# A change to a kernel

A Trainium2 kernel in raw Bass. Each change is traced through the code before it is run; then its result is given, and at the end why.

## The inputs

From the reference program:

~~~python
D_MODEL = 1024
BATCH = 1
SEQ = 512
DEPTH = 1
HEAD_DIM = 64
DIL_GROUPS = ((128, 1), (512, 4), (2048, 16))
DIL_HEADS_PER_GROUP = 4
N_DIL_HEADS = DIL_HEADS_PER_GROUP * len(DIL_GROUPS)
N_SB_HEADS = 8
DIL_WIDTH = N_DIL_HEADS * HEAD_DIM
DIL_OUT_WIDTH = DIL_HEADS_PER_GROUP * HEAD_DIM
SB_WIDTH = N_SB_HEADS * HEAD_DIM
D_FF = 4 * D_MODEL
BLOCK = 128
RMS_EPS = 1e-6
NEG_INF = -1e30
IN_COLS = 3 * DIL_WIDTH + 3 * SB_WIDTH + 2 * D_MODEL
SPLITS = (DIL_WIDTH, 2 * DIL_WIDTH, 3 * DIL_WIDTH,
          3 * DIL_WIDTH + SB_WIDTH, 3 * DIL_WIDTH + 2 * SB_WIDTH, 3 * DIL_WIDTH + 3 * SB_WIDTH,
          3 * DIL_WIDTH + 3 * SB_WIDTH + D_MODEL)
CHUNK = 64
N_META = 16
EPS = 1e-6
POOL_WIDTH = 512
POOL_GROUPS = 4
POOL_GROUP_DIM = POOL_WIDTH // POOL_GROUPS
POOL_WINDOWS = (2, 4, 8, 16)
GLA_HEADS = 4
GLA_DK = 64
GLA_DV = 128
GLA_KEY = GLA_HEADS * GLA_DK
GLA_VAL = GLA_HEADS * GLA_DV
GLA_GATE_RANK = 16
GLA_TAU = 16.0
D_FF_2 = 4 * D_MODEL
def setup_inputs(seed=0):
    out = dict(first_inputs(seed))
    for name, value in second_inputs(seed + 1).items():
        if name != "x":
            out[name + "_2"] = value
    return out
def setup_inputs(seed=0):
    import zlib
    import numpy as np
    out = dict(_drawn_inputs(seed))
    spreads = {}
    factors = {'norm_mix_g': 4.122,
     'b_gate': 8.0,
     'b_gate_2': 3.797,
     'gla_norm_2': 4.107,
     'norm_mlp_g': 4.287}
    for name, (base, spread) in spreads.items():
        noise = np.random.default_rng([zlib.crc32(name.encode()), seed]).standard_normal(out[name].shape)
        drawn = base * np.exp(spread * noise) if base else spread * noise
        out[name] = __import__('jax').numpy.asarray(drawn.astype(out[name].dtype))
    for name, factor in factors.items():
        out[name] = (out[name] * factor).astype(out[name].dtype)
    return out
~~~

## The kernel

This version passes the check below. Parts that the changes do not touch are left out, as marked.

~~~python
from contextlib import ExitStack
import concourse.bass as bass
from concourse import mybir
F32 = mybir.dt.float32
F32R = mybir.dt.float32r
I32 = mybir.dt.int32
BF16 = mybir.dt.bfloat16
U32 = mybir.dt.uint32
ALU = mybir.AluOpType
ACT = mybir.ActivationFunctionType
AX_X = mybir.AxisListType.X
P = 128
DM = 1024
KT = DM // P
S1 = 512
META = 16
S2 = META + S1
ONE, ALL, REAL = 1, 2, 3
HALF2 = S2 // 2
DH = 64
# ... lines 21 to 25 left out
HB = 256
# ... lines 27 to 31 left out
CH, NCH = 64, 9
# ... lines 33 to 36 left out
LEVELS = (64, 32, 16, 8, 4, 2)
# ... lines 38 to 40 left out
T_QKV_A, T_GATE_A, T_QKV_B, T_GATE_B, T_UP_A, T_UP_B, T_OUT, T_MLP = 0, 18, 26, 38, 46, 54, 62, 70
# ... lines 42 to 55 left out
def make_loads():
    loads, t = [], 0
    def add(name, at, kt, slabs):
        nonlocal t
        loads.append((name, at, kt, slabs, t))
# ... lines 61 to 65 left out
    def rows(name, base):
# ... lines 67 to 69 left out
    rows("w_in_rows", 14 * P)
    wide("w_in", 3 * DIL_W + 3 * SB_W, 8)
    wide("w_in", 3 * DIL_W, 8)
    rows("w_in_rows", 3 * DIL_W + 8 * P)
# ... lines 74 to 141 left out
def build(nc, d):
# ... lines 143 to 148 left out
    def weight_view(name, at, kt, cols):
        if name == "pool_mix":
            return d["w_pool_mix_2"][0].rearrange("g c e -> c g e")
        if name in ("mlp_out", "mlp_out_2"):
            c, i = at
            w = d["w_mlp_out" if name == "mlp_out" else "w_ff2_2"][0]
            return w[c * DM:(c + 1) * DM, i * 256:(i + 1) * 256].rearrange("(k p) n -> p k n", p=P)
        if name == "w_in_rows":
            i, col = at
# ... lines 158 to 161 left out
        return w[:, at:at + cols].rearrange("(k p) n -> p k n", p=P)
    ctx = ExitStack()
    with ctx:
# ... lines 165 to 173 left out
        F = sb("F", [P, 2, S2])
        SQ = sb("SQ", [P, 2, META + S2])
        SS, RS = sb("SS", [P, S2]), sb("RS", [P, S2])
        RS1 = SS[:, 0:S1]
        ident, ones = sb("ident", [P, P]), sb("ones", [P, P], F32R)
# ... lines 179 to 201 left out
        ps = ctx.enter_context(nc.psum_tensor("ps", [P, 8, 512], F32))
        def region(at, *shape):
# ... lines 204 to 206 left out
            assert at + n <= AR, (at, shape)
            v = arena[:, at:at + n]
# ... lines 209 to 223 left out
        Sg = [F[:, :, :].rearrange("p a b -> p (a b)"), SQ[:, :, :].rearrange("p a b -> p (a b)")]
        Vs = [SQ[:, :, :].rearrange("p a b -> p (a b)")[:, 0:DM].rearrange("p (c x) -> p c x", c=4),
              F[:, :, :].rearrange("p a b -> p (a b)")[:, 0:DM].rearrange("p (c x) -> p c x", c=4)]
        PTb = [region(13072, 2, 512), region(14096, 2, 512)]
# ... lines 228 to 297 left out
        sb_scores, sb_rest, sb_take, sb_scan, sb_probs = (
            sem("sb_scores"), sem("sb_rest"), sem("sb_take"), sem("sb_scan"), sem("sb_probs"))
        newest_ready = sem("newest_ready")
        qk_hi, qk_lo = sem("qk_hi"), sem("qk_lo")
        sb_pt_psum, sb_pt_copied, sb_pv = sem("sb_pt_psum"), sem("sb_pt_copied"), sem("sb_pv")
# ... lines 303 to 341 left out
        def parity_rows(r):
            return slice(CH - CH * r, 2 * CH - CH * r)
# ... lines 344 to 368 left out
        def sums_split(norm):
            buf = (BB if norm in (0, 3) else AA)[:, :, :, :].rearrange("p a k n -> p (a k n)")
            at = 0 if norm == 0 else 4 * 7 * HB
            return buf[:, at:at + S1], buf[:, at + S1:at + 2 * S1]
# ... lines 373 to 427 left out
            return ps[:, 2 + a // 2, a % 2 * 256:a % 2 * 256 + 256] if value_start(t) == T_V_A else ps[:, 4 + a, :]
        def value_blocks(w, t):
            return w[:, t % 2, :].rearrange("p (k n) -> p k n", k=4 if value_start(t) == T_V_A else 2)
        def raw_slab(t):
            p, half, kt, n = slab[t]
            if value_start(t) is not None:
                return raw[:, p % 2, half * DM:(half + 1) * DM].rearrange("p (k n) -> p k n", k=KT)
            return raw_half(p % 2, half, kt, n)
        def lr_slab(col):
            return w_slab(wh, T2_LR % 2, KT)[:, :, col:col + 16]
        def first_raw(q):
            return raw[:, 0, q * S1:(q + 1) * S1].rearrange("p (k t n) -> p t k n", k=2, t=2)
        def first_weights(w, q):
            return w[:, :, q * 256:(q + 1) * 256].rearrange("p t (k n) -> p t k n", k=2)
        def w_slab(w, slot, kt):
            return w[:, slot, 0:kt * P].rearrange("p (k n) -> p k n", k=kt)
        def by_block(ap):
            return ap.rearrange("p (n c r) -> p n r c", n=4, c=4)
        def by_class(ap):
            return ap.rearrange("p (c i) -> p i c", c=4)
        def oa_bank(k):
            return 7 - k % 2
        def oT_view(k):
            return ps[:, oa_bank(k), 0:2 * P].rearrange("p (a c r) -> p a c r", a=2, c=4)
        def oa_view(t, n):
            return t[:, 0:2, n * P:(n + 1) * P].rearrange("p a (r c) -> p a c r", c=4)
        def dil_unit(u):
            n, jp = 3 - u // 2, u % 2
            nb, w = 1 if n == 0 else 2, 32 * (n + 1)
            return n, jp, nb, w, nb * P
        def qk_high(i):
            return (Bh if i < 4 else Bl)[:, 2 + i % 4, 0:S1]
        def qk_plain(i):
            return qb[:, i, :] if i < 4 else kb[:, i - 4, :]
        def sb_unit(w):
            n, hp = 3 - w // 4, w % 4
# ... lines 464 to 469 stand in the diff
            return 7 - n % 2
        def level_ref(y):
            l, j = y // 2, y % 2
            c0 = 1 if l < len(LEVELS) else 0
            b = LEVELS[l] if l < len(LEVELS) else CH
            at = b // 2 - 1 if l < len(LEVELS) else CH - 1
            v = bS[:, j, c0 * CH:(c0 + 8) * CH].rearrange("p (a b) -> p a b", b=b)
            return v, v[:, :, at:at + 1].to_broadcast([P, S1 // b, b]), b
        U_DIAG, U_END, U_START = 2 * len(LEVELS), 2 * len(LEVELS) + 2, 2 * len(LEVELS) + 4
        def exp_no(y):
            return y if y < U_DIAG else y - 2
        NORMED, HIDDEN = {ONE: (Bh, Bl), REAL: (Ah, Al)}, {ONE: (Ah, Al), REAL: (Bh, Bl)}
        MLPS = {ONE: (T_MLP, N_HID, first_mlp), REAL: (T2_MLP, N2_HID, second_mlp)}
        block = ctx.enter_context(nc.Block())
        @block.sync
        def _(sp):
            def load_x(i):
                at = slice(i * 256, (i + 1) * 256)
                sp.dma_start(xnat[:, :, at], d["x"][0].rearrange("(a p) d -> p a d", p=P)[:, :, at])\
                  .then_inc(x_in[i], 16)
            def params():
                row = 0
                for name, n in (("norm_mlp_g", 8), ("norm_final_g", 8), ("norm_mix_2", 8),
                                ("norm_ffn_2", 8), ("norm_final_2", 8), ("b_gate", 16), ("b_gate_2", 2),
                                ("pool_scale_2", 4), ("gla_norm_2", 4)):
                    v = d[name] if len(d[name].shape) == 1 else d[name][0]
                    sp.dma_start(vrow[row:row + n, :], v.rearrange("(a b) -> a b", b=P)).then_inc(params_in, 16)
                    row += n
                sp.dma_start(mnat[0:META, :], d["meta_tokens_2"]).then_inc(params_in, 16)
                for i in range(2):
                    sp.dma_start(wgu[16 * i:16 * i + 16, :], d["w_gate_up_2"][0]).then_inc(params_in, 16)
            def load(p):
                name, at, kt, n, t = loads[p]
                if p >= 2:
                    sp.wait_ge(lo_ready, loads[p - 2][4] + loads[p - 2][3])
                view = weight_view(name, at, kt, n * P)
# ... lines 506 to 563 left out
        def _(pool):
# ... lines 565 to 570 left out
            after(pool.memset(ident[:, :], 0.0))
            pool.memset(ones[:, :].bitcast(F32), 1.0).then_inc(consts_ready, 1)
            pool.affine_select(out=ident[:, :], in_=ident[:, :], compare_op=ALU.not_equal, fill=1.0, base=0,
# ... lines 574 to 583 left out
            for c in range(4):
                rows = slice(32 * c, 32 * c + 32)
                pool.iota(DI0[rows, :], pattern=[[-1, 256]], base=P + c, channel_multiplier=4).then_inc(di_ready, 1)
                pool.wait_ge(di_ready, 2 * c + 1)
                pool.iota(DI4[rows, :], pattern=[[-1, 128]], base=96, channel_multiplier=1).then_inc(di_ready, 1)
# ... lines 589 to 644 left out
            def s13_sums(which, c, q):
# ... lines 646 to 648 left out
                rows, cols = w[c * DM:(c + 1) * DM, :], slice(q * 256, (q + 1) * 256)
                right = slice(q * 256 + P, (q + 1) * 256)
# ... lines 651 to 655 left out
                for o, s in ((0, S3), (1, S1_)):
                    at = slice(q * 256 + o * P, q * 256 + o * P + P)
                    pool.dma_start(blk(sums[:, s]), rows[0:S1, at].rearrange("(k p) n -> p k n", p=P))                        .then_inc(s13_base, 16)
                pool.wait_ge(s13_base, 32 * u + 32)
                for kappa, s in ((0, S3), (1, S1_)):
                    pool.dma_start(blk(sums[:, s]), rows[kappa * S1:(kappa + 1) * S1, right]
# ... lines 662 to 730 left out
        def _(act):
            act.dma_start(grow[0:KT, :], d["norm_mix_g"][0].rearrange("(a b) -> a b", b=P)).then_inc(gain_in, 16)
            def convert(t):
# ... lines 734 to 740 left out
                if t == T2_LR:
                    act.activation(lr_slab(0), raw_slab(t)[:, :, 0:16], ACT.Copy).then_inc(hi_ready, 1)
                else:
                    act.activation(w_slab(wh, t % 2, kt), raw_slab(t), ACT.Copy).then_inc(hi_ready, 1)
            def split(n, dst, src):
                act.wait_ge(f_ready, staged(n))
                act.activation(dst, src, ACT.Copy).then_inc(hi_split, 1)
# ... lines 748 to 753 left out
            def feed(norm, n, m, col, kind, dst=None, ready=None):
# ... lines 755 to 758 left out
                act.activation((Ah if dst is None else dst)[:, m, 0:width(kind)], X[:, m, S2 - width(kind):S2],
                               ACT.Copy, scale=vecT[:, col + m:col + m + 1]).then_inc(hi_split, 1)
                if m < KT - 1:
                    square(norm, m, kind)
            def stats(norm):
                act.wait_ge(consts_ready, 3)
                act.wait_ge(stat_done, norm + 1)
                act.activation(RS[:, 0:S1], ps[:, 7, :], ACT.Sqrt, bias=epsb[:, 0:1], scale=1.0 / DM)\
                   .then_inc(sqrt_ready, 1)
            def gate(t, g, col=None):
                act.wait_ge(evac_done, t + 1)
                act.activation(g, g, ACT.Tanh, bias=halfb[:, col:col + 1] if col is not None else 0.0,
                               scale=0.5).then_inc(gate_done, 1)
            def strassen_chunk(which, c):
# ... lines 773 to 776 left out
                def slab_weights(j):
# ... lines 778 to 780 left out
                    act.activation(w_slab(wh, j % 2, KT), raw_half((p0 + i) % 2, j % 2, KT, 2), ACT.Copy)\
                       .then_inc(hi_ready, 1)
                def upper_left(q):
                    act.wait_ge(w_landed[(p0 + 4 + q) % 2], landed_count(p0, 4 + q) + 64 * c)
                    act.activation(blk(Sh[:, 0:S1]), quarter(p0 + 4 + q, 0, 0), ACT.Copy).then_inc(a11_hi, 1)
                def first_sums(q):
                    act.wait_ge(s13_sum[q % 2], 16 * pairs + 32 * (q // 2) + 32)
                    act.activation(Sh[:, S1:3 * S1], first_and_third(q), ACT.Copy).then_inc(s13_hi, 1)
                def second_sum(q):
                    act.wait_ge(s2_sum, pairs + q + 1)
                    act.activation(wh[:, 0, S1:DM], sums[:, S2_], ACT.Copy).then_inc(s2_hi, 1)
                def fourth_sum(q):
                    act.wait_ge(s4_sum, pairs + q + 1)
                    act.activation(wh[:, 0, 0:S1], sums[:, S4], ACT.Copy).then_inc(s4_hi, 1)
                def last_sums(q):
                    act.wait_ge(s4_sum, pairs + q + 1)
                    act.activation(wh[:, 0, :], sums[:, S4:S2_ + 1].rearrange("p s n -> p (s n)"), ACT.Copy)\
                       .then_inc(s4_hi, 1)
                def lower(q):
                    act.activation(lower_slot(wh), lower_pair(p0 + 4 + q), ACT.Copy).then_inc(hi_ready, 2)
                for j in range(8):
# ... lines 802 to 814 left out
                    if j < 4:
                        act.activation(hidden_part(Hh, k, B11, 2), first_half(k)[:, 0:2].rearrange("p b n -> p (b n)"),
                                       ACT.Copy).then_inc(hid_hi, 1)
                    else:
                        act.activation(hidden_part(Hh, k, T2_, 2), second_half[:, 0:2].rearrange("p b n -> p (b n)"),
                                       ACT.Copy).then_inc(hid_hi, 1)
# ... lines 821 to 823 left out
                        act.activation(hidden_part(Hh, k, T4, 3), second_half[:, 2:5].rearrange("p b n -> p (b n)"),
                                       ACT.Copy).then_inc(hid_hi, 1)
# ... lines 826 to 830 left out
                for q in range(4):
# ... lines 832 to 841 left out
                    else:
                        act.wait_ge(blk_done, done + 5)
                        act.wait_ge(w_landed[p0 % 2], landed_count(p0, 8) + 64 * c)
                        act.activation(w_slab(wh, 0, KT), raw_half(p0 % 2, 0, KT, 2), ACT.Copy).then_inc(hi_ready, 1)
                        act.wait_ge(slab_done, t + 16)
                        act.activation(w_slab(wh, 1, KT), raw_half(p0 % 2, 1, KT, 2), ACT.Copy).then_inc(hi_ready, 1)
            def mlp_last():
                t0, n0, w = T_MLP + 16 * (CHUNKS - 1), N_HID, width(ONE)
                for j in range(16):
# ... lines 851 to 855 left out
                    else:
# ... lines 857 to 866 left out
                        act.activation(SQ2[:, m % 2, :], x, ACT.Square, scale=vecT[:, G_FIN + m:G_FIN + m + 1])\
                           .then_inc(sq2_ready, 1)
                        act.activation(Bh[:, m, META:S2], x, ACT.Copy, scale=gain2[:, m:m + 1])\
                           .then_inc(hi_split, 1)
                        if m == 0:
                            act.activation(Bh[:, :, 0:META], meta2, ACT.Copy).then_inc(meta_hi, 1)
                    if j == 7:
                        convert(t + 2)
                for i, (sums_done, n, sq) in enumerate(((ss_done, 16, SS[:, 0:S1]), (ss2_done, 8, SS2[:, META:S2]))):
                    act.wait_ge(sums_done, n)
                    act.activation(first_sums_hi[:, i], sq, ACT.Copy).then_inc(first_hi, 1)
# ... lines 878 to 885 left out
            def block_high(hi, src, i):
                act.activation(two(hi, i), src, ACT.Copy).then_inc(tw_hi, 1)
            def mlp_tokens():
                t0, Hh = T_TOK - 8, hidden_high(REAL)
                squares, fourths = 8 * 2 * (CHUNKS - 1), 4 * 2 * (CHUNKS - 1)
                for j in range(8):
# ... lines 892 to 905 left out
                    if j < 4:
                        act.activation(hidden_part(Hh, k, B11, 2), first_half(k)[:, 0:2].rearrange("p b n -> p (b n)"),
                                       ACT.Copy).then_inc(hid_hi, 1)
                    else:
                        act.activation(hidden_part(Hh, k, T2_, 2), second_half[:, 0:2].rearrange("p b n -> p (b n)"),
                                       ACT.Copy).then_inc(hid_hi, 1)
                        act.wait_ge(t4_diff, fourths + k + 1)
                        act.activation(hidden_part(Hh, k, T4, 3), second_half[:, 2:5].rearrange("p b n -> p (b n)"),
                                       ACT.Copy).then_inc(hid_hi, 1)
# ... lines 915 to 923 left out
                act.activation(rows_of(RU), ps[:, 4:6, :], ACT.Copy).then_inc(mid_read, 1)
# ... lines 925 to 928 left out
                act.activation(rows_of(R22), ps[:, 6:8, :], ACT.Copy).then_inc(mid_read, 1)
# ... lines 930 to 937 left out
                def square_out(src, col, n):
                    if n > 0:
                        act.wait_ge(y_sq, n)
                    act.activation(waste[:, 0:src.shape[1]], src, ACT.Square, scale=DM ** -0.5,
# ... lines 942 to 954 left out
                for a in range(2):
# ... lines 956 to 960 left out
                    act.activation(out_tile(a)[:, S1:DM], out_tile(a)[:, S1:DM], ACT.Copy, scale=r_tok[:, a:a + 1])\
# ... lines 962 to 964 left out
            def x_copy(m):
                act.wait_ge(act_ready, N_MIX + m + 1)
                act.activation(X[:, m, META:S2], ps[:, X_BANKS[m % 6], :], ACT.Copy).then_inc(xt_copied_act, 1)
            def x_hi(m):
                act.wait_ge(xt_psum, m + 1)
                act.activation(Ah[:, m, 0:S1], ps[:, X_BANKS[m % 6], :], ACT.Copy,
                               scale=vecT[:, G_MIX + m:G_MIX + m + 1]).then_inc(hi_split, 1)
# ... lines 972 to 995 left out
            for t in range(T_QKV_A + 3, T_GATE_A):
                convert(t + 1)
                if t == T_QKV_A + 9:
                    act.wait_ge(vec_ready, 1)
                    act.activation(halfb[:, :], vecT[:, B_GATE:B_GATE + 16], ACT.Copy, scale=0.5)\
                       .then_inc(halfb_ready, 1)
                if T_QKV_A + 5 <= t < T_QKV_A + 13:
                    if t == T_QKV_A + 5:
                        act.wait_ge(x_diag, 5)
                    act.activation(*class_order(t - T_QKV_A - 5, Bh, Ah), ACT.Copy).then_inc(class_hi, 1)
            convert(T_GATE_A + 1)
            act.wait_ge(halfb_ready, 1)
            def dil_exp(u):
# ... lines 1009 to 1011 left out
                for b in range(2):
                    x = 2 * u + b
                    act.activation(Lg[u % 2][:, b, 0:ncol], Lg[u % 2][:, b, 0:ncol], ACT.Exp,
                                   bias=stat[:, 1, x:x + 1], scale=0.125,
                                   accum_out=stat[:, 2, x:x + 1]).then_inc(probs_ready, 1)
            def dil_copy(u):
# ... lines 1018 to 1020 left out
                if u >= 2:
                    act.wait_ge(pv_done, u - 1)
                act.activation(PT[u % 2][:, :, 0:ncol], ps[:, 4:6, 0:ncol], ACT.Copy).then_inc(pt_copied, 1)
            def dil_scale(u):
                _, jp, _, w, c1 = dil_unit(u)
                ncol = c1 + 2 * w
                act.wait_ge(rden_done, u + 1)
                for b in range(2):
                    x = 2 * u + b
                    act.activation(Lg[u % 2][:, b, 0:ncol], Lg[u % 2][:, b, 0:ncol], ACT.Copy,
                                   scale=stat[:, 3, x:x + 1]).then_inc(p_norm, 1)
            def oa_hi_copy(k):
                act.wait_ge(pv_done, 2 * k + 2)
                act.activation(oa_view(Bh, 3 - k), oT_view(k), ACT.Copy).then_inc(oa_hi, 1)
            def qk_high_copy(i):
                act.wait_ge(evac_done, T_QKV_B + i + 1)
                act.activation(qk_high(i), qk_plain(i), ACT.Copy).then_inc(qk_hi, 1)
            for u in range(DIL_STEPS):
                if u >= 1:
                    convert(T_GATE_A + u + 1)
                if 0 <= u - 3 < 8:
                    dil_copy(u - 3)
                if 0 <= u - 2 < 8:
                    dil_scale(u - 2)
                if 0 <= u - 1 < 8:
                    dil_exp(u - 1)
                if u >= 5 and u % 2 == 1:
                    oa_hi_copy((u - 5) // 2)
                if 1 <= u <= 8:
                    gate(T_GATE_A + u - 1, GA[:, u - 1, :], u - 1)
                if u > 8:
                    qk_high_copy(u - 9)
            for t in range(T_GATE_A + DIL_STEPS, T_GATE_B):
                convert(t + 1)
                if t - 1 < T_V_B:
                    qk_high_copy(t - 1 - T_QKV_B)
# ... lines 1057 to 1075 stand in the diff
                act.activation(Bh[:, 2:6, n * P:(n + 1) * P],
                               ps[:, ob_bank(n), :].rearrange("p (a b) -> p a b", a=4), ACT.Copy).then_inc(ob_hi, 1)
            for i in range(SB_STEPS):
                if i % 2 == 0 and i < 16:
# ... lines 1080 to 1089 stand in the diff
                    gate(T_GATE_B + i // 2 - 1, GB[:, i // 2 - 1, :], 8 + i // 2 - 1)
            for t in range(T_UP_A + SB_STEPS - 16, T_UP_B + 1):
                convert(t + 1)
            for m in range(KT):
                convert(T_UP_B + m + 2)
                split(N_MERGE + m, Ah[:, m, 0:S1], F[:, (N_MERGE + m) % 2, 0:S1])
            act.preload_act_table(ACT.Sqrt)
            for m in range(KT):
                if m >= 1:
                    convert(T_OUT + m + 1)
                feed(1, N_MLP + m, m, G_MLP, ONE, Bh, lambda: act.wait_ge(evac_done, T_OUT + m + 1))
            convert(T_MLP + 1)
            stats(1)
            mlp(ONE)
            def decay_exp():
                act.preload_act_table_set(EXP_LN_SET)
                for j in range(2):
                    u, e = UU[:, j, :], E2
                    act.wait_ge(u_ready, 2)
                    if j == 1:
                        act.wait_ge(la_ready, 1)
                    act.activation(e, u, ACT.Abs).then_inc(u_abs, 1)
                    act.wait_ge(u_abs, j + 1)
                    act.activation(e, e, ACT.Exp, scale=-1.0).then_inc(u_exp, 1)
                    act.wait_ge(u_exp, j + 1)
                    act.activation(e, e, ACT.Ln, bias=1.0).then_inc(u_ln, 1)
                for j in range(2):
                    act.wait_ge(bs_ready, j + 1)
                    act.activation(ebe[:, j, :], bS[:, j, CH - 1:PADL:CH], ACT.Exp, scale=1.0 / TAU)\
                       .then_inc(ebe_ready, 1)
            def job(what):
                kind = what[0]
                if kind == "decay":
                    decay_exp()
                elif kind == "v_rows":
                    h = what[1]
                    act.wait_ge(vr_psum, h + 1)
                    act.activation(Vn[:, 0:4, h * P:(h + 1) * P],
                                   ps[:, 6 + h % 2, :].rearrange("p (m d) -> p m d", m=4), ACT.Copy)\
                       .then_inc(vr_copied, 1)
                    if h == 3:
                        act.wait_ge(vr_psum, 5)
                        act.activation(Vn[0:CH, 4, :], ps[0:CH, 6, :], ACT.Copy).then_inc(vr_copied, 1)
                elif kind == "unit_d":
# ... lines 1134 to 1139 left out
                    if y < U_START:
# ... lines 1141 to 1143 left out
                        act.activation(e, e, ACT.Exp, scale=-1.0 / TAU).then_inc(d_exp, 1)
                    else:
                        act.wait_ge(qk_ready, y - 2 + 1)
                        act.activation(e, bS[:, j, CH:], ACT.Exp, scale=1.0 / TAU).then_inc(d_exp, 1)
                elif kind == "unit_mm":
                    y = what[1]
                    if U_END <= y < U_START:
                        j = y - U_END
                        act.wait_ge(kn_psum, j + 1)
                        act.activation(Kn[:, j, :], ps[:, 6 + j, :], ACT.Copy).then_inc(kn_copied, 1)
# ... lines 1154 to 1175 left out
            def evac(t):
# ... lines 1177 to 1180 left out
                elif T2_R <= t < T2_PM:
# ... lines 1182 to 1185 left out
                    act.activation(G2[:, i % 2, :], sr[:, i, :], ACT.Tanh, scale=0.5).then_inc(silu_tanh, 1)
# ... lines 1187 to 1216 left out
        def _(dve):
# ... lines 1218 to 1258 left out
            def scaled(t, dst, kind, rows=P):
                scale = RS[0:rows, META:S2] if kind == REAL else RS[0:rows, 0:width(kind)]
                dve.wait_ge(slab_done, t + 1)
                dve.tensor_tensor(tokens(dst, kind), dense_psum(t, kind)[0:rows], tokens(scale, kind), ALU.mult)\
# ... lines 1263 to 1461 left out
            def mlp_tokens():
# ... lines 1463 to 1527 left out
                for i in range(2):
                    y, of = out_tile(2 + i), slice(i * S1, (i + 1) * S1)
# ... lines 1530 to 1629 left out
            for a in range(4):
                dve.tensor_scalar(diag_hi[:, a * P:(a + 1) * P], ident[:, :], stat[:, 4, 8 + a:9 + a], None, ALU.mult)\
                   .then_inc(x_diag, 1)
            dve.wait_ge(x_diag, 4)
            for a in range(4):
                dve.scalar_tensor_tensor(out=diag_lo[:, a * P:(a + 1) * P], in0=ident[:, :],
# ... lines 1636 to 1643 left out
            def value_rows(dst, t, r):
                dve.wait_ge(slab_done, t + 1)
                narrow = value_start(t) == T_V_A
                cols = slice(0, 256) if narrow else slice(256, 768) if t < T_GATE_A else slice(0, S1)
                for a in range(4):
                    mul = dve.tensor_scalar(dst[:, a, cols], value_part(t, a), r[:, a:a + 1], None, ALU.mult)
# ... lines 1650 to 1670 left out
            def dil_softmax(u):
# ... lines 1672 to 1684 left out
                two = slice(2 * u, 2 * u + 2)
# ... lines 1686 to 1688 left out
            def dil_norm(u):
                two = slice(2 * u, 2 * u + 2)
# ... lines 1691 to 1717 left out
            def qk_low_part(i):
                dve.wait_ge(qk_hi, i + 1)
                dve.tensor_tensor(qk_low[:, i, :], qk_plain(i), qk_high(i), ALU.subtract).then_inc(qk_lo, 1)
            for t in range(T_GATE_A + DIL_STEPS, T_GATE_B + 1):
                qkv_b(t - 1)
                if t < T_GATE_B:
                    convert(t + 1)
                if t == T_GATE_A + DIL_STEPS:
                    for i in range(t - 1 - T_QKV_B):
                        qk_low_part(i)
                elif t - 2 < T_V_B:
                    qk_low_part(t - 2 - T_QKV_B)
            def sb_probs_of(w):
                nk = sb_unit(w)[2]
                after, s = rest(w, nk, 1), pair(Sg[w % 2], nk)
                newest = NEWEST[:, 512 - nk:512][:, ::-1]
                dve.wait_ge(sb_rest, w + 1)
                if w == 0:
                    dve.wait_ge(newest_ready, 3)
                for b in range(2):
                    dve.tensor_tensor_scan(after[:, b, ::-1], after[:, b, ::-1], newest, 0.0,
                                           ALU.mult, ALU.max).then_inc(sb_scan, 1)
                dve.wait_ge(sb_scan, 2 * w + 2)
                dve.wait_ge(sb_take, w + 1)
                dve.tensor_tensor(s, s, after, ALU.mult).then_inc(sb_probs, 1)
            def merge_a(m):
                gated(T_UP_A + m, m, GA[:, m, :], GA[:, m, :], ONE)
            def ob_lo(k):
                n = 3 - k
                dve.wait_ge(ob_hi, k + 1)
                dve.tensor_tensor(Bl[:, 2:6, n * P:(n + 1) * P],
                                  ps[:, ob_bank(n), :].rearrange("p (a b) -> p a b", a=4),
                                  Bh[:, 2:6, n * P:(n + 1) * P], ALU.subtract).then_inc(ob_ready, 1)
            for i in range(SB_STEPS):
                if i % 2 == 0 and 2 <= i <= 16:
                    scaled(T_GATE_B + i // 2 - 1, GB[:, i // 2 - 1, :], ONE)
                elif i > 16:
                    merge_a(i - 17)
                if i >= 16:
# ... lines 1757 to 1764 stand in the diff
                merge_a(m)
                convert(T_UP_A + m + 2)
            for m in range(KT):
                t = T_UP_B + m
                n = N_MERGE + m
                f = F[:, n % 2, 0:S1]
                if m >= 2:
                    dve.wait_ge(act_ready, n - 1)
                gated(t, 8 + m, GB[:, m, :], f, ONE)
                dve.wait_ge(evac_done, t + 1)
                dve.tensor_tensor(f, f, GA[:, m, :], ALU.add).then_inc(f_ready, 1)
                convert(t + 2)
                if m >= 1:
                    split(n - 1, Al[:, m - 1, 0:S1], F[:, (n - 1) % 2, 0:S1], Ah[:, m - 1, 0:S1])
            split(N_MERGE + 7, Al[:, 7, 0:S1], F[:, (N_MERGE + 7) % 2, 0:S1], Ah[:, 7, 0:S1])
            for m in range(KT):
                if m >= 1:
                    convert(T_OUT + m + 1)
                add_half(T_OUT + m, m, ONE)
                feed(1, N_MLP + m, m, G_MLP, ONE, Bh, Bl)
            convert(T_MLP + 1)
            stats(1)
            mlp(ONE)
            def first_stats():
                dve.wait_ge(stat_done, 3)
                dve.tensor_scalar(RS1, ps[:, 7, :], 1.0 / DM, EPS, ALU.mult, ALU.add).then_inc(ms1_step, 1)
                dve.wait_ge(ms1_step, 1)
                dve.tensor_scalar(RS[:, META:S2], RS1, EPS, None, ALU.mult).then_inc(ms1_step, 1)
                dve.wait_ge(ms1_step, 2)
                dve.scalar_tensor_tensor(out=RS[:, META:S2], in0=ps[:, 6, :], scalar=1.0 / DM, in1=RS[:, META:S2],
                                         op0=ALU.mult, op1=ALU.add)
                dve.tensor_scalar(RS[:, 0:META], ps[:, 5, 0:META], 1.0 / DM, EPS, ALU.mult, ALU.add)\
                   .then_inc(ms_ready, 1)
                dve.wait_ge(sqrt_ready, 3)
                dve.reciprocal(RS[:, :], RS[:, :]).then_inc(rstd_ready, 1)
# ... lines 1800 to 1869 left out
            def job(what):
# ... lines 1871 to 1964 left out
                elif kind == "o_norm":
# ... lines 1966 to 1969 left out
                    for q in range(2):
                        half = slice(q * 4 * CH, (q + 1) * 4 * CH)
# ... lines 1972 to 2022 left out
        def _(pe):
# ... lines 2024 to 2048 left out
            def value_unit(t, Oh, Ol):
# ... lines 2050 to 2053 left out
                for k in range(k0, k0 + tiles):
                    for a in range(4):
                        of = slice(a * P, (a + 1) * P)
# ... lines 2057 to 2072 left out
            def slab_with_stats(t, ops, kind, ready, sums, at):
                slab_start(t)
                products(t, t % 2, KT, *ops, 0, kind, 0, at, ready)
                sums()
                products(t, t % 2, KT, *ops, 0, kind, at, KT, ready).then_inc(slab_done, 1)
            def strassen_chunk(which, c):
# ... lines 2079 to 2082 left out
                upper, lower = slice(0, S1), slice(S1, DM)
# ... lines 2084 to 2139 left out
            def mlp_tokens():
# ... lines 2141 to 2144 left out
                def turn(bank, m0, token, first):
                    for m in range(4):
                        mm = pe.matmul(ps[:, bank, m * P:(m + 1) * P], X[:, m0 + m, META + token:META + token + P],
                                       ident[:, :], is_transpose=True, start=(first and m == 0), stop=False,
# ... lines 2149 to 2193 left out
            def turn_x(m):
# ... lines 2195 to 2200 left out
                for a in range(4):
                    mm = pe.transpose(ps[:, X_BANKS[m % 6], a * P:(a + 1) * P],
                                      xnat[:, a, m * P:(m + 1) * P], ident[:, :])
                mm.then_inc(xt_psum, 1)
            def turn_vectors():
                pe.wait_ge(params_in, 16 * 12)
                pe.wait_ge(gain_ready, 1)
                pe.transpose(ps[:, 5, 0:G_MIX], vrow[0:G_MIX, :], ident[0:G_MIX, 0:G_MIX]).then_inc(vec_psum, 1)
                for m in range(KT):
                    mm = pe.transpose(ps[:, 4, m * META:(m + 1) * META], mnat[0:META, m * P:(m + 1) * P],
                                      ident[0:META, 0:META])
                mm.then_inc(meta_psum, 1)
            def warm(n):
                for _ in range(n):
                    pe.matmul(ps[:, 1, 0:P], ident[:, :], ident[:, :], start=True, stop=True)
# ... lines 2216 to 2218 left out
            pe.transpose(ps[:, 5, 0:KT], grow[0:KT, :], ident[0:KT, 0:KT]).then_inc(gain_psum, 1)
# ... lines 2220 to 2269 left out
            for t in range(2, T_GATE_A):
# ... lines 2271 to 2288 left out
                if t == T_V_A - 2:
                    pe.wait_ge(x_diag, 5)
                    for c in range(4):
                        mm = pe.transpose(ps[:, 6, c * P:(c + 1) * P], RS[:, c:S1:4], ident[:, :])
                    mm.then_inc(r_turned, 1)
            def dil_scores(u):
# ... lines 2295 to 2297 left out
                for b in range(2):
                    rows = slice(DH * b, DH * b + DH)
                    pe.matmul(ps[:, 2 + b, 0:c1], qa[rows, jp, n * P:(n + 1) * P],
                              ka[rows, jp, (n + 1 - nb) * P:(n + 1) * P], start=True, stop=True)
                for g in (1, 2):
                    i, col = 2 * g + jp, c1 + (g - 1) * w
                    for c in range(4):
                        for b in range(2):
                            rows = slice(DH * b, DH * b + DH)
                            mm = pe.matmul(ps[32 * c:32 * c + 32, 2 + b, col:col + w],
                                           qa[rows, i, n * P + 32 * c:n * P + 32 * c + 32],
                                           ka[rows, i, c * P:c * P + w], start=True, stop=True)
                mm.then_inc(scores_done, 1)
            def dil_turn(u):
# ... lines 2312 to 2318 left out
                for b in range(2):
                    for i in range(nb):
                        pe.transpose(ps[:, 4 + b, i * P:(i + 1) * P], lg[:, b, i * P:(i + 1) * P], ident[:, :])
                for b in range(2):
                    if n < 2:
                        mm = pe.transpose(ps[0:2 * w, 4 + b, c1:c1 + P], lg[:, b, c1:c1 + 2 * w], ident[:, :])
                        continue
                    for g in range(2):
                        mm = pe.transpose(ps[0:w, 4 + b, c1 + g * P:c1 + (g + 1) * P],
                                          lg[:, b, c1 + g * w:c1 + (g + 1) * w], ident[:, :])
                mm.then_inc(pt_psum, 1)
            def dil_pv(u):
# ... lines 2331 to 2343 left out
                if n < 2 and jp == 0:
                    pe.wait_ge(vs_landed, 64)
                for g in (1, 2):
                    for c in range(4):
                        for b in range(2):
                            j, at = 2 * jp + b, jp * P + 32 * c
                            if n < 2:
                                if g == 2:
                                    mm = pe.matmul(ps[DH * b:DH * b + DH, oa_bank(k), at:at + 32],
                                                   Vs[n][0:2 * w, c, j * DH:(j + 1) * DH],
                                                   PT[u % 2][0:2 * w, b, c1 + 32 * c:c1 + 32 * c + 32],
                                                   start=False, stop=True, skip_group_check=True)
                                continue
                            head = 4 * g + 2 * jp + b
                            col, at = c1 + (g - 1) * P + 32 * c, jp * P + 32 * c
                            mm = pe.matmul(ps[DH * b:DH * b + DH, oa_bank(k), at:at + 32],
                                           Vna[0:w, c, head * DH:(head + 1) * DH], PT[u % 2][0:w, b, col:col + 32],
                                           start=False, stop=(g == 2), skip_group_check=True)
                mm.then_inc(pv_done, 1)
            pe.wait_ge(late_scaled, 2)
            for u in range(DIL_STEPS):
                full_slab(T_GATE_A + u, Ah, Al, 0, ONE)
                if 0 <= u - 2 < 8:
                    dil_turn(u - 2)
                if u % 2 == 0 and 0 <= u - 4 < 8:
                    dil_pv(u - 4)
                    dil_pv(u - 3)
                if u < 8:
                    dil_scores(u)
            for t in range(T_GATE_A + DIL_STEPS, T_GATE_B):
                if t < T_V_B:
                    full_slab(t, Ah, Al, 0, ONE)
                    continue
                if t == T_V_B:
                    pe.wait_ge(pt_copied, 8)
                    pe.wait_ge(oa_ready, 4)
# ... lines 2380 to 2394 stand in the diff
                n, hp, nk = sb_unit(w)
# ... lines 2396 to 2407 stand in the diff
                pe.wait_ge(sb_pt_copied, w + 1)
                if w == 0:
                    pe.wait_ge(evac_done, T_GATE_B)
                if hp == 0 and w >= 8:
                    pe.wait_ge(ob_ready, w // 4 - 1)
                for i in range(n + 1):
                    for b in range(2):
                        h = 2 * hp + b
                        mm = pe.matmul(ps[DH * b:DH * b + DH, ob_bank(n), hp * P:(hp + 1) * P],
                                       Vnb[:, i, h * DH:(h + 1) * DH], PTb[w % 2][:, b, i * P:(i + 1) * P],
                                       start=(i == 0), stop=(i == n), skip_group_check=True)
                mm.then_inc(sb_pv, 1)
            for i in range(SB_STEPS):
                if i < 16:
                    t = T_GATE_B + i // 2
                    if i % 2 == 0:
                        slab_start(t)
                    mm = products(t, t % 2, KT, Ah, Al, 0, ONE, 4 * (i % 2), 4 * (i % 2) + 4)
                    if i % 2:
                        mm.then_inc(slab_done, 1)
                else:
# ... lines 2429 to 2441 stand in the diff
            for t in range(T_UP_B, T_OUT):
                full_slab(t, Bh, Bl, 2, ONE)
            for t in range(T_OUT, T_MLP):
                full_slab(t, Ah, Al, 0, ONE, split_ready(N_MERGE) if t == T_OUT else None)
            mlp(ONE)
            def first_stats():
                pe.wait_ge(meta_sums, 2)
                pe.wait_ge(first_lo, 1)
                pe.matmul(ps[:, 7, :], ones[:, :], first_sums_hi[:, 0], start=True, stop=False)
                pe.matmul(ps[:, 7, :], ones[:, :], first_sums_lo[:, 0], start=False, stop=True)
                pe.wait_ge(first_lo, 2)
                pe.matmul(ps[:, 6, :], ones[:, :], first_sums_hi[:, 1], start=True, stop=False)
                pe.matmul(ps[:, 6, :], ones[:, :], first_sums_lo[:, 1], start=False, stop=True)
                pe.matmul(ps[:, 5, 0:META], ones[:, :], meta_sums_hi, start=True, stop=False)
                pe.matmul(ps[:, 5, 0:META], ones[:, :], meta_sums_lo, start=False, stop=True).then_inc(stat_done, 1)
            pe.wait_ge(meta_split, 1)
            slab_with_stats(T2, (Bh, Bl), ALL, split_ready(N2_MIX), first_stats, 6)
            def job(what):
                kind = what[0]
                if kind == "gate_up":
                    pe.wait_ge(evac_done, T2_LR + 1)
                    pe.wait_ge(ms_ready, 2)
                    for j in range(2):
                        for half in range(2):
                            mm = pe.matmul(ps[:, 4 + 2 * j + half, 0:HALF2], wgu[:, j * P:(j + 1) * P],
                                           lr[0:32, half * HALF2:(half + 1) * HALF2], start=True, stop=True)
                        mm.then_inc(gu_psum, 1)
                elif kind == "v_rows":
                    h = what[1]
                    pe.wait_ge(evac_done, T2_V + h + 1)
                    if h >= 2:
                        pe.wait_ge(vr_copied, h - 1)
                    else:
                        pe.wait_ge(u_ready, 2)
                    for m in range(4):
                        mm = pe.transpose(ps[:, 6 + h % 2, m * P:(m + 1) * P], v2[:, h, m * P:(m + 1) * P], ident[:, :])
                    mm.then_inc(vr_psum, 1)
                    if h == 3:
                        pe.wait_ge(vr_copied, 3)
                        for g in range(4):
                            mm = pe.transpose(ps[0:CH, 6, g * P:(g + 1) * P], v2[:, g, 4 * P:PADL], ident[:, :])
                        mm.then_inc(vr_psum, 1)
                elif kind == "unit_mm":
# ... lines 2485 to 2502 left out
                    else:
                        for m in range(4):
                            mm = pe.transpose(ps[:, 6 + j, m * P:(m + 1) * P], Kp[:, j, m * P:(m + 1) * P], ident[:, :])
                        mm.then_inc(kn_psum, 1)
                elif kind == "kv":
# ... lines 2508 to 2511 left out
                    for j in range(2):
                        for c in range(8):
                            i, rows = c // 2, slice(CH * (c % 2), CH * (c % 2) + CH)
                            for hh in range(2):
                                b = 64 * hh
                                mm = pe.matmul(ps[b:b + 64, 4 + 2 * j + c % 2, i * P:(i + 1) * P],
                                               Kn[rows, j, i * P + b:i * P + b + 64],
                                               Vn[rows, i, (2 * j + hh) * P:(2 * j + hh + 1) * P], start=True, stop=True)
                        mm.then_inc(kv_psum, 1)
                elif kind == "o_mm":
# ... lines 2522 to 2528 left out
                    for hh in range(2):
                        h = 2 * j + hh
                        for c, i, q, r in chunks:
                            rows = parity_rows(r)
                            mm = pe.matmul(ps[CH * q:CH * q + CH, 4 + 2 * hh + r, i * P:(i + 1) * P],
                                           sc[rows, j, hh * 4 * CH + c // 2 * CH:hh * 4 * CH + (c // 2 + 1) * CH],
                                           Vn[rows, (c + 1) // 2, h * P:(h + 1) * P],
# ... lines 2536 to 2546 left out
                elif kind == "o_scale":
# ... lines 2548 to 2550 left out
                    for hh in range(2):
                        pe.wait_ge(o_copied, 2 * j + hh + 1)
                        for r in range(2):
                            for i in range(2):
                                e = 2 * i + r
                                mm = pe.transpose(ps[:, 1 + 2 * hh, e * P:(e + 1) * P],
                                                  On[:, hh, (2 * r + i) * P:(2 * r + i + 1) * P], ident[:, :])
# ... lines 2558 to 2609 left out
~~~

## The check

Each version is built for the chip and then run in the instruction-level simulator with its race detector on. The run must end, and the outputs must be finite and agree with the reference within bounds. A version can fail by a data race, a semaphore race, a deadlock, NaN or inf, wrong values, a read of memory that it has not written, or a refusal by the build. The simulator fills memory that was never written with NaN and refuses most reads of bytes that still belong to an earlier tile.

## Change 1, to the kernel above

~~~diff
--- before.py
+++ after.py
@@ -464,6 +464,18 @@
             return n, hp, P * (n + 1)
         def pair(buf, nk):
             return buf[:, 0:2 * nk].rearrange("p (a b) -> p a b", a=2)
+        SB_DOUBLE = 8
+        def sb_step(i, lag):
+            w = i - lag
+            if w < SB_DOUBLE:
+                return [w] if w >= 0 else []
+            return [w, w + 1] if w % 2 == 0 and w < 16 else []
+        def sb_visited(w):
+            return w + 2 if w >= SB_DOUBLE and w % 2 == 0 else w + 1
+        def sb_columns(w):
+            nk = sb_unit(w)[2]
+            at = nk * (w % 2) if w >= SB_DOUBLE else 0
+            return slice(at, at + nk)
         def rest(w, nk, shift=0):
             return Cs[w % 2][:, :, 512 - nk + shift:512 + shift]
         def ob_bank(n):
@@ -1057,19 +1069,20 @@
             act.preload_act_table(ACT.Sigmoid)
             def sb_sigmoids(w):
                 n, hp, nk = sb_unit(w)
-                act.wait_ge(sb_scores, w + 1)
+                score = ps[:, 2:4, sb_columns(w)]
+                act.wait_ge(sb_scores, sb_visited(w))
                 if w >= 2:
                     act.wait_ge(sb_probs, w - 1)
-                act.activation(rest(w, nk), ps[:, 2:4, 0:nk], ACT.Sigmoid, scale=-0.125).then_inc(sb_rest, 1)
+                act.activation(rest(w, nk), score, ACT.Sigmoid, scale=-0.125).then_inc(sb_rest, 1)
                 if w >= 2:
                     act.wait_ge(sb_pt_psum, w - 1)
-                act.activation(pair(Sg[w % 2], nk), ps[:, 2:4, 0:nk], ACT.Sigmoid, scale=0.125).then_inc(sb_take, 1)
+                act.activation(pair(Sg[w % 2], nk), score, ACT.Sigmoid, scale=0.125).then_inc(sb_take, 1)
             def sb_copy(w):
                 nk = sb_unit(w)[2]
-                act.wait_ge(sb_pt_psum, w + 1)
+                act.wait_ge(sb_pt_psum, sb_visited(w))
                 if w >= 2:
                     act.wait_ge(sb_pv, w - 1)
-                act.activation(PTb[w % 2][:, :, 0:nk], ps[:, 4:6, 0:nk], ACT.Copy).then_inc(sb_pt_copied, 1)
+                act.activation(PTb[w % 2][:, :, 0:nk], ps[:, 4:6, sb_columns(w)], ACT.Copy).then_inc(sb_pt_copied, 1)
             def ob_hi_copy(k):
                 n = 3 - k
                 act.wait_ge(sb_pv, 4 * k + 4)
@@ -1080,10 +1093,10 @@
                     convert(T_GATE_B + i // 2 + 1)
                 elif i >= 16:
                     convert(T_UP_A + i - 16 + 1)
-                if 0 <= i - 3 < 16:
-                    sb_copy(i - 3)
-                if 0 <= i - 1 < 16:
-                    sb_sigmoids(i - 1)
+                for w in sb_step(i, 3):
+                    sb_copy(w)
+                for w in sb_step(i, 1):
+                    sb_sigmoids(w)
                 if i >= 7 and (i - 7) % 4 == 0:
                     ob_hi_copy((i - 7) // 4)
                 if i % 2 == 0 and 2 <= i <= 16:
@@ -1757,8 +1770,8 @@
                     convert(T_UP_A + i - 16 + 1)
                 elif i % 2 == 0:
                     convert(T_GATE_B + i // 2 + 1)
-                if 0 <= i - 1 < 16:
-                    sb_probs_of(i - 1)
+                for w in sb_step(i, 1):
+                    sb_probs_of(w)
                 if i >= 7 and (i - 7) % 4 == 0:
                     ob_lo((i - 7) // 4)
             for m in range(SB_STEPS - 17, KT):
@@ -2380,15 +2393,16 @@
                 value_unit(t, Ah, Al)
             def sb_scores_mm(w):
                 n, hp, nk = sb_unit(w)
-                if w >= 1:
+                cols = sb_columns(w)
+                if w == 0:
+                    pe.wait_ge(qk_lo, 8)
+                elif w < SB_DOUBLE or w % 2 == 0:
                     pe.wait_ge(sb_take, w)
-                else:
-                    pe.wait_ge(qk_lo, 8)
                 qh, ql, kh, kl = qk_high(hp), qk_low[:, hp, :], qk_high(4 + hp), qk_low[:, 4 + hp, :]
                 for i, (q, k) in enumerate(((qh, kh), (qh, kl), (ql, kh))):
                     for b in range(2):
                         rows = slice(DH * b, DH * b + DH)
-                        mm = pe.matmul(ps[:, 2 + b, 0:nk], q[rows, n * P:(n + 1) * P], k[rows, 0:nk],
+                        mm = pe.matmul(ps[:, 2 + b, cols], q[rows, n * P:(n + 1) * P], k[rows, 0:nk],
                                        start=(i == 0), stop=(i == 2))
                 mm.then_inc(sb_scores, 1)
             def sb_turn(w):
@@ -2396,12 +2410,13 @@
                 pe.wait_ge(sb_probs, w + 1)
                 if w == 0:
                     pe.wait_ge(evac_done, T_GATE_B)
-                if w >= 1:
+                if 1 <= w < SB_DOUBLE or w % 2 == 0 and w > 0:
                     pe.wait_ge(sb_pt_copied, w)
+                at = sb_columns(w).start
                 for b in range(2):
                     for i in range(n + 1):
-                        mm = pe.transpose(ps[:, 4 + b, i * P:(i + 1) * P], pair(Sg[w % 2], nk)[:, b, i * P:(i + 1) * P],
-                                          ident[:, :])
+                        mm = pe.transpose(ps[:, 4 + b, at + i * P:at + (i + 1) * P],
+                                          pair(Sg[w % 2], nk)[:, b, i * P:(i + 1) * P], ident[:, :])
                 mm.then_inc(sb_pt_psum, 1)
             def sb_pv_mm(w):
                 n, hp, nk = sb_unit(w)
@@ -2429,13 +2444,13 @@
                     if i == 16:
                         pe.wait_ge(oa_ready, 4)
                     full_slab(T_UP_A + i - 16, Bh, Bl, 0, ONE)
-                if 0 <= i - 2 < 16:
-                    sb_turn(i - 2)
+                for w in sb_step(i, 2):
+                    sb_turn(w)
                 if i % 2 == 0 and 0 <= i - 4 < 16:
                     sb_pv_mm(i - 4)
                     sb_pv_mm(i - 3)
-                if i < 16:
-                    sb_scores_mm(i)
+                for w in sb_step(i, 0):
+                    sb_scores_mm(w)
             for t in range(T_UP_A + SB_STEPS - 16, T_UP_B):
                 full_slab(t, Bh, Bl, 0, ONE)
             pe.wait_ge(ob_ready, 4)
~~~

### Trace

1. The hunks in order.
   - Helpers: `SB_DOUBLE = 8`, `sb_step`, `sb_visited`, `sb_columns`. They set which units a step visits, wait values and PSUM columns.
   - ACT `sb_sigmoids`/`sb_copy`: wait on `sb_visited(w)` of `sb_scores`/`sb_pt_psum`; read banks 2-3 and 4-5 at `sb_columns(w)`.
   - ACT and DVE step loops: iterate `sb_step(i, 3)` and `sb_step(i, 1)`.
   - PE `sb_scores_mm`: `sb_take` wait skipped for odd w >= 8; output in banks 2-3 at `cols`.
   - PE `sb_turn`: `sb_pt_copied` wait skipped for odd w >= 8; output in banks 4-5 at offset `at`.
   - PE loop: `sb_step(i, 2)` for turns and `sb_step(i, 0)` for scores; `sb_pv_mm` is as before.

2. Helper values. `sb_unit` gives nk = 512 for w 0-3, 384 for 4-7, 256 for 8-11, 128 for 12-15. Columns: w=8 0:256, w=9 256:512, w=12 0:128, w=13 128:256. A pair never mixes two nk, since 8, 10, 12 and 14 each share `w // 4` with the next unit. All fit 512 fp32, one bank. `sb_step(7,0)` is [7], `sb_step(8,0)` is [8,9], `sb_step(9,0)` is [], `sb_step(14,0)` is [14,15], `sb_step(16,0)` is []. Negative w gives []. Each unit is visited once, in ascending order on each engine, so the counters keep their meaning. `sb_visited(8)` = `sb_visited(9)` = 10.

3. Do the score writes of 9 touch the bank while ACT reads 8? `sb_sigmoids(8)` waits `sb_scores` >= 10, so both units have been written. The next writer is w=10, with `pe.wait_ge(sb_take, 10)`, reached when take 9 completes, after all earlier reads on ACT's FIFO. Scores 8 wait `sb_take` >= 8, so the reads of unit 7 (0:384) are over before unit 9, queued behind on PE, writes 256:512. Scores 12 wait 12. No collision in banks 2-3.

4. Can unit 9's `start=(i == 0)` spoil unit 8 in the same bank? The Trainium skill's PSUM page says the first matmul clears written bits over the bank's quadrants, not data. Unit 8's third pass has stopped in both banks before unit 9 begins, as PE matmuls complete in program order; nothing accumulates onto 0:256 afterwards. `dil_scores` likewise packs several started groups into one bank and reads the data afterwards. Row tiles: b=0 always writes bank 2 and b=1 bank 3, so two row tiles never meet in one bank. Closed.

5. Banks 4-5. Turn 8 waits `sb_pt_copied` >= 8, so copy 7 (0:384) is done; turn 9 writes 256:512 with no wait of its own, covered by turn 8's. `sb_copy(8)` waits `sb_pt_psum` >= 10, so no transpose is live while it reads. Turn 10 waits `sb_pt_copied` >= 10, both copies. Turn 12 waits 12, turn 14 waits 14. The transpose slices are 128 wide: w=9 has n=1, at 256 and 384, ending at 512; w=15 ends at 256.

6. SBUF double buffers still go by w % 2, so a pair occupies both slots. Sigmoid 8 overwrites `Cs[0]` after `sb_probs` >= 7 (unit 6) and `Sg[0]` after `sb_pt_psum` >= 7 (turn 6). Sigmoid 9 needs 8 and 8 (unit 7). Sigmoid 10 needs `sb_probs` >= 9 and `sb_pt_psum` >= 9. `PTb`: copy 8 needs `sb_pv` >= 7, copy 9 needs 8, copy 10 needs 9. DVE's `sb_probs_of(9)` waits `sb_rest` >= 10, `sb_scan` >= 20, `sb_take` >= 10: two scans a unit, consistent. Every reuse is covered.

7. Is there a cycle at the switch?
   - PE step 8: turn 6, pv 4 and 5, scores 8 (take 8 from ACT step 8's sigmoid 7, which needs turn 5 of PE step 7), scores 9.
   - ACT step 9: copy 6 (turn 6), sigmoids 8 and 9; take 9 needs turn 7.
   - PE step 9: turn 7 needs probs 8 (DVE step 8) and copied 7 (copy 6, earlier in ACT step 9). No later ACT item is needed.
   - ACT step 10: copy 7 needs `sb_pt_psum` >= 8 and `sb_pv` >= 6, given at PE steps 9 and 8.
   - PE step 10: turns 8 and 9 need probs 9 and 10 (DVE step 9) and copied 8; then pv 6 and 7, scores 10 and 11 on take 10.
   - ACT step 11: copies 8 and 9 need `sb_pt_psum` 10 and `sb_pv` 7 and 8, all of PE step 10.
   
   No backward edge.

8. Middle and tail. PE step 12: turns 10, 11 need probs 12 (DVE step 11) and copied 10; pv 8, 9 need copied 9, 10 and `ob_ready` >= 1 (DVE step 7); scores 12, 13 need take 12 (ACT step 11). PE step 14: turns 12, 13, pv 10, 11, scores 14, 15. ACT step 15: sigmoid 15 needs `sb_pt_psum` >= 14, from PE step 14. PE step 16: turns 14, 15 on probs 16 (DVE step 15), pv 12, 13 with `ob_ready` >= 2 (DVE step 11). ACT step 17: copies 14, 15 with `sb_pv` 13 and 14. PE step 18: pv 14, 15. `ob_hi_copy` at 11, 15 and 19 wants `sb_pv` 8, 12 and 16, from PE steps 10, 14 and 18. The definition of `SB_STEPS` is left out; the latest new visit, step 17, precedes the unchanged step 19 item.

9. Aliases. `qk_high` lives in `Bh`/`Bl` rows 2-5, which `ob_hi_copy` and `ob_lo` overwrite. k=1 writes columns 256:384 after `sb_pv` 8; scores from w=8 on read only keys and queries below 256. k=2 writes 128:256 after `sb_pv` 12, when scores 8-11 are done, and units 12-15 read 0:128. k=3 waits 16. `Sg` lies over `F` and `SQ`; its last reader, turn 15, now comes at step 16, ahead of the T_UP_B writes to `F`. Nothing moved behind a reuse.

10. Operands. `score` is [P, 2, nk], the shape of `rest(w, nk)` and `pair(...)`; ACT reads fp32 PSUM, legal, and each partition stays in place. The new names are defined in `build` before the engine blocks use them. The scores loop passes `cols` as output and `0:nk` for keys, equal widths.

11. Weighing. The riskiest new access is PE's unguarded write of unit 9 (and 11, 13, 15) into banks that ACT reads for its partner. It is closed on one side by the partner's `sb_take` / `sb_pt_copied` wait, on the other by `sb_visited(w)` holding ACT until both units are written. No wait can be met early, no cycle forms, and no value changes place without its reader. The forecast is a pass, with a small remainder for the left-out slab and convert lines.

Verdict before the run: it passes the check (chance of passing: 93 in 100).

### Result

The version passed the check. It also gave the right result on a Trainium2 chip.

## Why change 1 passed

A near version failed with a data race:

~~~text
PsumBankConflict: PSUM bank conflict (core 0): Activation READ(ps) and the earlier PE WRITE(ps) both use PSUM bank 2, partitions 0-31, and nothing orders them: the earlier instruction is PE instruction #1595 and engine Activation is only synchronized with PE instructions through #1590.
Prior Instruction I-6329 :  PE Matmult out=[dt.float32@ps_set+1280:[[4096, 128], [1, 256]]] in=[dt.float32r@BB_set+5808:[[8448, 64], [1, 256]], dt.float32r@qk_low_set+640:[[4096, 64], [1, 128]]] start_tensor_calc=False stop_tensor_calc=True tile_size=(64, 128) tile_position=(0, 0) 
[cut]
~~~

From that version to this one:

~~~diff
--- before.py
+++ after.py
@@ -471,4 +471,6 @@
                 return [w] if w >= 0 else []
             return [w, w + 1] if w % 2 == 0 and w < 16 else []
+        def sb_visited(w):
+            return w + 2 if w >= SB_DOUBLE and w % 2 == 0 else w + 1
         def sb_columns(w):
             nk = sb_unit(w)[2]
@@ -1069,5 +1071,5 @@
                 n, hp, nk = sb_unit(w)
                 score = ps[:, 2:4, sb_columns(w)]
-                act.wait_ge(sb_scores, w + 1)
+                act.wait_ge(sb_scores, sb_visited(w))
                 if w >= 2:
                     act.wait_ge(sb_probs, w - 1)
@@ -1078,5 +1080,5 @@
             def sb_copy(w):
                 nk = sb_unit(w)[2]
-                act.wait_ge(sb_pt_psum, w + 1)
+                act.wait_ge(sb_pt_psum, sb_visited(w))
                 if w >= 2:
                     act.wait_ge(sb_pv, w - 1)
~~~

The riskiest place is PE writing the second unit of a pair with no wait of its own into a bank that ACT reads for the first. Unit 9 goes to columns 256:512 of banks 2 and 3 while unit 8 lies in 0:256. Distinct columns do not help: the message faults the bank, and the Trainium skill's PSUM page says two engines must be kept apart by bank and quadrant, not by address.

`act.wait_ge(sb_scores, sb_visited(w))` keeps it right: for w = 8 it asks for 10, so both units are written before ACT reads. The other side is held by `pe.wait_ge(sb_take, w)` of the next even unit.

The near version asked for `w + 1`, that is 9. Its message fits exactly: output offset 1280 is 2*512 + 256, and `qk_low` offset 640 is hp 1, n 1, hence w = 9, the third pass with b = 0. That is the fifth of unit 9's six matmuls; #1595 is five after #1590, so #1590 is likely unit 8's last, the one that raised `sb_scores` to 9. The ACT read is likely `sb_sigmoids(8)`.

`sb_copy` had the same short wait on banks 4 and 5, but there another wait closes the gap: copy 8 also waits `sb_pv` >= 7, and PE issues pv 6 at step 10 behind turns 8 and 9, so turn 9 is complete when copy 8 reads. Copies 10, 12 and 14 are covered in the same way.

The trace in hindsight. The forecast was right. Step 3 decided it: `sb_scores` >= 10 before unit 8 is read, and `sb_take` >= 10 before unit 10 is written. Step 5 gives the same for the transposes. Recounted, the pair columns, the buffer waits of step 6 (7 and 7 for w = 8, 8 and 8 for w = 9) and the step order around 8 to 18 all hold. Step 8 left `SB_STEPS` open because its definition is not printed; the pass settles that the step loop is long enough for the check. The clean chip result agrees with the bank argument.

To carry over. When two units are packed side by side in one PSUM bank and the second write loses its own wait, check that the reader of the first waits until the second is written too, since disjoint columns of a bank do not separate two engines.
